# A change to a kernel

A Trainium2 kernel in raw Bass. Each change is traced through the code before it is run; then its result is given, and at the end why.

## The inputs

From the reference program:

~~~python
D_MODEL = 2048
BATCH = 1
SEQ = 256
DEPTH = 1
CHUNK = 64
D_CONV = 1024
CONV_WIDTH = 31
N_HEADS = 16
HEAD_DIM = 64
D_ATTN = N_HEADS * HEAD_DIM
IDX_HEADS = 16
IDX_DIM = 64
TOPK_MAX = 256
Q_BLOCK = 128
N_BRANCH = 2
D_FF = -(-8 * D_MODEL // (3 * 256)) * 256
EPS = 1e-6
SZ_GLU = 2 * D_CONV
SZ_IQ = IDX_HEADS * IDX_DIM
SZ_GATE = N_BRANCH * D_MODEL
OFF_1 = SZ_GLU
OFF_2 = OFF_1 + D_ATTN
OFF_3 = OFF_2 + D_ATTN
OFF_4 = OFF_3 + D_ATTN
OFF_5 = OFF_4 + SZ_IQ
OFF_6 = OFF_5 + IDX_DIM
OFF_7 = OFF_6 + IDX_HEADS
D_IN = OFF_7 + SZ_GATE
MIX_WIDTH = D_MODEL
ATTN_WIDTH = MIX_WIDTH // 2
CONV_WIDTH_2 = MIX_WIDTH - ATTN_WIDTH
N_HEADS_2 = 8
HEAD_DIM_2 = ATTN_WIDTH // N_HEADS_2
QK_DIM = HEAD_DIM_2 // 2
CONV_K = 3
D_FF_2 = ((8 * D_MODEL + 3 * 256 - 1) // (3 * 256)) * 256
N_BUCKETS = 32
MAX_DISTANCE = 128
NORM_EPS = 1e-6
SUBLN_EPS = 1e-5
IN_COLS = 3 * ATTN_WIDTH + 3 * CONV_WIDTH_2
_drawn_inputs = setup_inputs
def setup_inputs(seed=0):
    out = dict(first_inputs(seed))
    for name, value in second_inputs(seed + 1).items():
        if name != "x":
            out[name + "_2"] = value
    return out
def setup_inputs(seed=0):
    import zlib
    import numpy as np
    out = dict(_drawn_inputs(seed))
    spreads = {}
    factors = {'b_conv_ln': 5.285,
     'g_post_ffn': 2.715,
     'lambda_q2_2': 8.0,
     'lambda_k2_2': 8.0,
     'lambda_q1_2': 8.0,
     'lambda_k1_2': 8.0,
     'subln_gain_2': 2.93}
    for name, (base, spread) in spreads.items():
        noise = np.random.default_rng([zlib.crc32(name.encode()), seed]).standard_normal(out[name].shape)
        drawn = base * np.exp(spread * noise) if base else spread * noise
        out[name] = __import__('jax').numpy.asarray(drawn.astype(out[name].dtype))
    for name, factor in factors.items():
        out[name] = (out[name] * factor).astype(out[name].dtype)
    return out
~~~

## The kernel

This version passes the check below. Parts that the changes do not touch are left out, as marked.

~~~python
from collections import namedtuple
import numpy as np
import concourse.bass as bass
from concourse import mybir
T = 256
D = 2048
KW = 31
FCUT = [(0, 24), (24, 20)]
NRAW = 4
NSPL = 3
AHEAD = 2
ACTK = 24
# ... lines 13 to 16 left out
    at, out = 0, {}
# ... lines 18 to 31 left out
class Chunk:
    def __init__(self, kind, j, x, st, first, last, apart, by):
# ... lines 34 to 36 left out
        self.emptied = []
        self.before = None
class Plan:
    def __init__(self):
# ... lines 41 to 44 left out
        self.count = {"ACT": 0, "DVE": 0}
# ... lines 46 to 51 left out
    def chunk(self, kind, j, x, by, st=None, first=True, last=True, apart=False, evictions=2):
# ... lines 53 to 55 left out
        ch = Chunk(kind, j, x, st, first, last, apart, by)
        ch.before = self.last_of.get(st) if first else None
        self.chunks.append(ch)
        if last:
            for _ in range(evictions):
                self.count[by] += 1
                ch.emptied.append(self.count[by])
            self.last_of[st] = ch
        return ch
    def mm(self, ch, src, off, kt, n, k0, share=0.0):
# ... lines 66 to 85 left out
    def cols(self, ch, src, c, kgs, nkg, share=0.0):
# ... lines 87 to 90 left out
def make_plan():
# ... lines 92 to 100 left out
    for j in range(4):
        for n, c in enumerate(FIRST):
# ... lines 103 to 106 left out
            else:
                ch = p.chunk("part", (j, n), "h", "ACT" if j == 0 else "DVE", st=3 if n % 2 else 1)
# ... lines 109 to 122 left out
    for j in range(4):
        p.cols(p.chunk("attn", j, "at", "DVE"), "w_attn_out", j, range(2), 2, 0.75)
    p.here("conv")
    for j in range(4):
        p.cols(p.chunk("conv", j, "ct", "DVE"), "w_conv_out", j, range(2), 2, 0.5)
    p.here("wo")
    for j in range(4):
        p.cols(p.chunk("wo", j, "mix", "DVE", apart=j == 3), "w_o", j, range(4), 4, 0.9)
# ... lines 131 to 141 left out
    p.here("conv2")
    for j in range(2):
        p.cols(p.chunk("gatec2", j, "g0", "ACT"), "w_in_2", 8 + j, range(4), 4)
        p.cols(p.chunk("hc2", j, "g0", "DVE"), "w_in_2", 10 + j, range(4), 4)
        p.cols(p.chunk("gateb2", j, "g0", "ACT"), "w_in_2", 6 + j, range(4), 4)
    p.here("out2")
    for c in (0, 2):
# ... lines 149 to 152 left out
        for d in range(2):
            ch = p.chunk("out2c", c + d, "ct2", "DVE", st=two[d].st, first=False, apart=c + d == 3)
# ... lines 155 to 158 left out
def plan_ffn(p, layer, ext):
    for part, (f0, fn) in enumerate(FCUT):
        p.here(f"ffn{layer}{part}")
        for c in range(fn // 4):
            ch = p.chunk("gate", (layer, part, c), f"f{layer}", "ACT")
            p.cols(ch, "w_gate" + ext, f0 // 4 + c, range(4), 4)
            ch = p.chunk("up", (layer, part, c), f"f{layer}", "DVE")
            p.cols(ch, "w_up" + ext, f0 // 4 + c, range(4), 4, 0.25)
        p.here(f"down{layer}{part}")
        for j in range(4):
            ch = p.chunk("down", (layer, part, j), f"a{layer}{part}", "DVE" if part else "ACT", apart=part == 1 and j == 3)
# ... lines 170 to 177 left out
    def one(self, *step):
        self.n += 1
        assert self(*step)[1] == self.n, (step, self.n)
        return self.sem, 1
# ... lines 182 to 184 left out
    def wait_ge(self, sem, value):
        if self.passed.get(sem.name, 0) < value:
            self.passed[sem.name] = value
            self.engine.wait_ge(sem, value)
class Lane:
    def __init__(self):
        self.jobs, self.n = [], 0
    def begin(self, slot, job):
        self.n += 1
        self.jobs.append([slot, self.n, job])
    def slot(self, s):
# ... lines 196 to 201 left out
def build(nc, A):
# ... lines 203 to 212 left out
    P = make_plan()
    M = P.mark
# ... lines 215 to 230 left out
    MA = sb("MA", [2, 16])
# ... lines 232 to 235 left out
    SUMS = sb("SUMS", [60])
    WI = sb("WI", [2, 16])
    P0 = (nc.sbuf_base + 383) // 512 * 512 + 128
    def at(name, off, shape, dt=f32):
        return nc.alloc_sbuf_tensor_at(name, [128] + shape, dt, offset=P0 + off)
    qT = at("qT", 0, [8, T])
    kT = at("kT", 8192, [8, T])
# ... lines 243 to 247 left out
    GC = at("GC", 16384, [2, D])
# ... lines 249 to 254 left out
    kiT = at("kiT", 66560, [T])
    SC = at("SC", 67584, [2, T])
    MK = at("MK", 69632, [2, T])
    RB = at("RB", 41984, [8])
    RD = at("RD", 50176, [384])
    O2 = at("O2", 66560, [2, 1024])
    OH = at("OH", 71680, [384])
    PR = [PR0, at("PR1", 71680, [4, T])]
    LAMJ = at("LAMJ", 71680 + 1536, [128])
    CROW = at("CROW", 0, [D])
    LAMV = at("LAMV", 8192, [256])
    JUNK = at("JUNK", 75776, [D])
    PART = [at(f"PART{i}", o, [2, 512]) for i, o in enumerate([32768, 0, 4096, 8192, 12288, 46080])]
# ... lines 268 to 273 stand in the diff
    FO = at("FO", 50176, [2, D])
    FO2 = at("FO2", 16384, [2, D])
    GPB = at("GPB", 66560, [D])
    u2T = at("u2T", 32768, [8, 2 + T])
    BT = at("BT", 41984, [8, 256])
    CB = GT
    cv2 = GT[:, :].rearrange("p (c t) -> p c t", c=8)
    MIX = X
    RR = SUMS[:, 56:60]
    assert P0 + 75776 + 2048 * 6 <= nc.sbuf_usable_end
    bank = [nc.alloc_psum_tensor(f"bank{i}", [128, 512], f32) for i in range(6)]
    both = nc.alloc_psum_tensor("bank67", [128, 2, 512], f32)
    bank += [both[:, 0, :], both[:, 1, :]]
# ... lines 287 to 304 left out
    def tri(ap, a):
        return ap.rearrange("p (a b) -> p a b", a=a)
    def cs(j):
        return slice(j * 512, j * 512 + 512)
    def tk(t):
        return slice(t * 128, t * 128 + 128)
    def pair(ap, c):
        return ap[:, c:c + 2, :].rearrange("p a b -> p (a b)")
    S = nc.alloc_semaphore
# ... lines 314 to 318 left out
    emptied = {"ACT": S("act_emptied"), "DVE": S("dve_emptied")}
    ada_done = S("ada_done")
    def steps(name, items):
        return Steps(nc, name, items)
    R = range
# ... lines 324 to 379 left out
    res_act = [
        steps("res0_act", ["root0", "mroot0", "root1", "mroot1"]),
        steps("res1_act", ["root0", "root1", *QT, "mroot0", "mroot1"]),
        steps("res2_act", ["root0", "root1", *QT, "mroot0", "mroot1"]),
        steps("res3_act", ["root0", "root1"])]
    xx_dve = steps("xx_dve", ["mean"])
    xm_dve = steps("xm_dve", [(j, t) for j in R(4) for t in R(2)])
    mm_act = steps("mm_act", [(j, t) for j in R(4) for t in R(2)])
    part_pe = [steps(f"part{n}_pe", list(R(0, 16, 2))) for n in R(3)]
    part_act = [steps(f"part{n}_act", list(R(16))) for n in R(3)]
    m_dve = steps("m_dve", [s for c in R(0, 16, 2) for s in (("full", c), ("full", c + 1), ("lo", c))])
    g_dve = [None] + [steps(f"g{n}_dve", list(R(16))) for n in (1, 2)]
    f_items = [(p, c) for p in R(2) for c in R(FCUT[p][1] // 4)]
# ... lines 393 to 402 stand in the diff
                     + ["root", "hi0", "hi1"]) for t in R(2)]
    dif_dve = [steps(f"dif{t}_dve", [(k, g) for g in R(4) for k in
                                     ("l0", "l1", "l2", "l3", "max", "rec", "lm0", "a0", "w0", "lm1", "a1", "w1")]
                     + ["mean", "inv", "norm", "ev0", "lo0", "ev1", "lo1"]) for t in R(2)]
    c2_dve = steps("c2_dve", ["pad", *[(j, c) for c0 in (0, 4) for j in R(3) for c in R(c0, c0 + 4)], "mean", "inv",
                              *[("norm", c) for c in R(8)], *[("lo", c) for c in R(0, 8, 2)]])
    c2_act = steps("c2_act", ["sq", "root", *[("hi", c) for c in R(0, 8, 2)]])
    c2_pe = steps("c2_pe", ["sum"])
    ends = {ch.p1: ch for ch in P.chunks if ch.last}
    aparts = [ch for ch in P.chunks if ch.apart]
    final = {"wo": 0, "out2c": 2}
    last_of = dict(zip((ch.p1 for ch in aparts), range(4)))
    def chunk_of(kind, j):
        return next(ch for ch in P.chunks if ch.kind == kind and ch.j == j and ch.last)
    def empty(kind, j, t):
        ch = chunk_of(kind, j)
        return emptied[ch.by], ch.emptied[t]
# ... lines 420 to 484 left out
    def tj_ready(name, t):
        if name == "qi0":
            return empty("first0", 3, t)
        if name == "k4":
            return empty("k1", 0, t)
        if name in ("u0", "u4"):
            return u_dve(int(name == "u4"), t)
        return empty("part", (3, {"qi4": 1, "q0": 7, "q4": 8, "k0": 9}[name]), t)
    TJ_SLOT = [63, 64, 65, 66, 71, 72, 75, 76, 77, 78, 79, 80, 81, 82, 83, 91, 92]
    SEL0 = M["kiwi"] + 4
    ATT0 = M["kiwi"] + 19
    CONV0 = 78
    SUM0 = 163
    def conv_slot(n):
# ... lines 499 to 505 stand in the diff
        return 4 * (q - 2) + 3
    def dif_bank(t, k):
        return {"L0": (7, 6), "L1": (5, 5), "TR": (7, 5), "PV": (7, 6), "OT0": (7, 5), "OT1": (7, 6)}[k][t]
    def turn_slot(n, part, c):
        last = c == FCUT[part][1] // 4 - 1
        return M[f"ffn{n}{part}"] + 16 * c + 17, 4 if last else 2
    def rows_of(n, j, t):
        if n == 0:
            return empty("wo", j, t)
        if n == 2:
            return empty("out2c", j, t)
        return times[n](j, t)
    def sync(e):
# ... lines 519 to 549 left out
    def tensor(e):
        w = Waits(e)
        lane = Lane()
        def transposes(dst, src, n):
            for r in R(n):
                i = e.transpose(dst[:, r * 128:r * 128 + 128], src[:, r * 128:r * 128 + 128], ident[:, :])
            return i
        def piece(s):
# ... lines 558 to 562 left out
            if s == ch.p0 and ch.before:
                w.wait_ge(emptied[ch.before.by], ch.before.emptied[-1])
# ... lines 565 to 642 left out
        def t_job(n):
# ... lines 644 to 646 left out
            if TJ[n] == "ki":
                w.wait_ge(*empty("kiwi", 0, 0))
# ... lines 649 to 658 left out
        def select():
            w.wait_ge(*tj_act("qi4", 1))
            w.wait_ge(*tj_act("ki"))
            w.wait_ge(*empty("part", (3, 9), 1))
# ... lines 663 to 672 left out
        def attend(t):
# ... lines 674 to 677 left out
            for g in R(4):
# ... lines 679 to 684 left out
                for r in R(4):
# ... lines 686 to 688 left out
                    i = e.matmul(o, qT[base:base + 64, hh // 2, tk(t)], kT[base:base + 64, hh // 2, 0:nk],
# ... lines 690 to 699 left out
                w.wait_ge(*empty("part", (3, 6), t))
                w.wait_ge(*empty("v1", 0, t))
# ... lines 702 to 773 left out
                        m.then_inc(*part_pe[n].one(c))
        def norm_parts(n):
            for q in R(4):
                if n == 0:
                    modulated(q)
                    yield 2 if q else 1
                else:
                    gained(n, q)
                    yield 1
        def t2_job(i):
            name, j, t = TJ2[i]
            if i:
                w.wait_ge(*(gated(*TJ2[i - 1]) if TJ2[i - 1][0] == "g" else t2_act(*TJ2[i - 1])))
# ... lines 787 to 796 stand in the diff
                w.wait_ge(*empty("gateb2", j, t))
                src = stg[4 + t]
            transposes(bank[4], src, 4).then_inc(*t2_pe.one(name, j, t))
            yield 1
# ... lines 801 to 807 stand in the diff
                if g:
                    w.wait_ge(*dif_act[t]("o", g - 1))
                if t == 0:
                    w.wait_ge(*dif_act[1]("cp", g))
                elif g:
                    w.wait_ge(*dif_dve[0]("l3", g - 1))
                for r in R(4):
                    hh = 4 * g + r
                    base = 64 * (hh % 2)
                    o = b[f"L{r % 2}"][:, r // 2 * 256:r // 2 * 256 + nk]
                    i = e.matmul(o, qT[base:base + 64, hh // 2, tk(t)], kT[base:base + 64, hh // 2, 0:nk],
                                 start=True, stop=True)
                i.then_inc(*dif_pe[t].one("L", g))
# ... lines 821 to 830 left out
                for j in R(2):
                    if g >= 2 * j:
                        w.wait_ge(*empty("v2", j, 1))
# ... lines 834 to 860 left out
        w.wait_ge(*pro_act("csil", 3))
        lane.begin(GT_SLOT[0] + 1, gt_row(0))
        lane.begin(GT_SLOT[1] + 1, gt_row(1))
        lane.begin(24, bias_rows())
        for n in R(len(TJ)):
            lane.begin(TJ_SLOT[n], t_job(n))
        lane.begin(SEL0, select())
        for t in R(2):
            lane.begin(ATT0 + 5 * (t == 0), attend(t))
        lane.begin(SUM0, conv_sums())
        for j in R(4):
            for t in R(2):
                lane.begin(M["conv"] + 4 * j + 6 + t, mix_t(j, t))
# ... lines 874 to 887 stand in the diff
        def copy(dst, src, scale=1.0):
            return e.activation(dst, src, ACT.Copy, scale=scale)
        def split(p):
            src, hi, lo = piece_aps(p)
            arrived(w, P.pieces[p].unit)
            if p >= NSPL:
                w.wait_ge(pe_done, p - NSPL + 1)
            copy(hi, src).then_inc(hi_done, 1)
        def square(junk, src, out):
            return e.activation(junk, src, ACT.Square, accum_out=out)
        def evict(ch, ts=R(2)):
            for t in ts:
                B = bank[2 * ch.st + t]
                if ch.kind == "first0":
                    w.wait_ge(*summed(ch, t))
                    copy(stg[4 + t][:, :], B[:, :]).then_inc(emptied["ACT"], 1)
                elif ch.kind == "part" and ch.j[0] == 0:
# ... lines 905 to 908 left out
                    copy(PART[n - 1][:, t, :] if n < 7 else X[:, t, cs(n - 7)], B[:, :]).then_inc(emptied["ACT"], 1)
                elif ch.kind == "kiwi" and t == 0:
                    w.wait_ge(*summed(ch, t))
                    w.wait_ge(*tj_pe("qi0", 1))
                    copy(stg[4][0:80, 0:T], bank[2 * ch.st][0:80, 0:T]).then_inc(emptied["ACT"], 1)
                elif ch.kind == "k1":
                    w.wait_ge(*summed(ch, t))
                    w.wait_ge(*tj_pe("ki"))
                    copy(stg[4 + t][:, :], B[:, :]).then_inc(emptied["ACT"], 1)
                elif ch.kind == "v1":
                    w.wait_ge(*summed(ch, t))
                    copy(VV[:, t, cs(1)], B[:, :]).then_inc(emptied["ACT"], 1)
                elif ch.kind in ("ga", "gc"):
                    w.wait_ge(*summed(ch, t))
                    if ch.kind == "ga":
                        w.wait_ge(*tj_pe("k0", 1))
                        dst = MIX
                    else:
                        for u in R(2):
                            w.wait_ge(*att_pe[u]("PV", 3))
                        dst = GC
                    e.activation(dst[:, t, cs(ch.j)], B[:, :], ACT.Tanh, scale=0.5).then_inc(emptied["ACT"], 1)
                elif ch.kind in ("wo", "out2c"):
# ... lines 932 to 936 left out
                    if n == 2 and i < 6:
                        w.wait_ge(*gated("g", 1, 1))
                        w.wait_ge(*c2_dve("norm", 7))
                        w.wait_ge(*t2_pe("g", 1, 1))
# ... lines 941 to 945 left out
                    square(stg[i % 6][:, :], B[:, :], SUMS[:, 8 * n + 4 * t + ch.j:8 * n + 4 * t + ch.j + 1]).then_inc(
                        *sq_act[n].one(ch.j, t))
                elif ch.kind == "gate":
# ... lines 949 to 953 left out
                    e.activation(SG[:, t, :], B[:, :], ACT.Silu,
                                 scale=RR[:, 2 + t:3 + t] if n else 1.0).then_inc(emptied["ACT"], 1)
                elif ch.kind == "down" and ch.j[1] == 0:
# ... lines 957 to 959 left out
                    copy(FO[:, t, cs(j)], B[:, :]).then_inc(emptied["ACT"], 1)
                elif ch.kind == "down":
                    n, _, j = ch.j
                    w.wait_ge(emptied["DVE"], ch.emptied[t])
                    i = 2 * j + t
                    w.wait_ge(*f_dve[n](1, 4))
                    if n == 0:
                        w.wait_ge(*gt_pe(1, 3))
                    if i >= 6:
                        w.wait_ge(*sq_act[2 * n + 1]((i - 6) // 2, t))
                    m = 2 * n + 1
                    square(stg[i % 6][:, :], FO[:, t, cs(j)], SUMS[:, 8 * m + 4 * t + j:8 * m + 4 * t + j + 1]).then_inc(
                        *sq_act[m].one(j, t))
                elif ch.kind in ("q2", "k2", "gateb2", "gatec2"):
                    w.wait_ge(*summed(ch, t))
                    w.wait_ge(*res_dve[1](f"minv{t}"))
# ... lines 976 to 988 stand in the diff
                    w.wait_ge(*res_dve[1](f"minv{t}"))
                    e.activation(VV[:, t, cs(ch.j)], B[:, :], ACT.Identity, scale=RR[:, t:t + 1]).then_inc(
                        emptied["ACT"], 1)
        def gate_free(n, part, c):
            if c:
                w.wait_ge(*f_turn[n](part, c - 1, 15))
            elif part:
                w.wait_ge(*f_turn[n](0, FCUT[0][1] // 4 - 1, 15))
            elif n:
                w.wait_ge(*t2_pe("g", 1, 1))
                w.wait_ge(*c2_dve("lo", 6))
                w.wait_ge(*sq_act[2](3, 1))
            else:
                w.wait_ge(*part_pe[0](14))
# ... lines 1003 to 1008 left out
        def first_h(g):
            for c in HG[g]:
                w.wait_ge(*fh_dve("h", c))
                copy(HTh[:, c, :], xT[:, c, :]).then_inc(*fh_act.one(c))
            yield 1
        def bias_rows():
            w.wait_ge(*rb_pe("rows"))
            copy(RD[0:8, :], bank[5][0:8, 0:384]).then_inc(*rb_act.one("rows"))
            yield 1
        def u_tanh(j, t):
            g = PART[2 + 2 * j][:, t, :]
            w.wait_ge(*empty("part", (3, 3 + 2 * j), t))
            e.activation(g, g, ACT.Tanh, scale=0.5).then_inc(*u_act.one(j, t))
            yield 1
        def t_job(n):
            w.wait_ge(*(tj_pe("ki") if TJ[n] == "ki" else tj_pe(*TJ[n])))
            if TJ[n] == "ki":
                copy(kiT[:, :], bank[5][:, 0:T]).then_inc(*tj_act.one("ki"))
                copy(WI[:, :, :], tri(bank[5][:, T:T + 160], 2)[:, :, 64:80]).then_inc(*tj_act.one("wi"))
            else:
                name, t = TJ[n]
                dst, c0, skip = {"qi": (qiT, 0, 0), "u0": (uT, 0, KW - 1), "u4": (uT, 4, KW - 1), "q0": (qT, 0, 0),
                                 "q4": (qT, 4, 0), "k0": (kT, 0, 0), "k4": (kT, 4, 0)}.get(name, (qiT, int(name[-1]), 0))
                if name == "qi0":
                    w.wait_ge(*fh_dve("lo", 15))
                copy(dst[:, c0:c0 + 4, skip + t * 128:skip + t * 128 + 128], tri(bank[5][:, :], 4),
                     0.5 if name[0] == "u" else 1.0).then_inc(*tj_act.one(name, t))
            yield 1
        def select():
            for hp in R(8):
# ... lines 1039 to 1042 left out
                e.activation(rel[hp % 2][:, :, 0:384], both[:, :, 0:384], ACT.Relu, scale=1.0 / 32).then_inc(
                    *sel_act.one(hp))
                yield 1
        def attend(t):
            nk = 128 * (t + 1)
            bs = [bank[7]] if t == 0 else [bank[6], bank[5]]
            for g in R(4):
# ... lines 1050 to 1060 left out
                for p in R(t + 1):
                    if g:
                        w.wait_ge(*att_pe[t]("PV", g - 1))
                    copy(stg[[0, 1, 3][t + p]][:, :], bs[p][:, :]).then_inc(*att_act[t].one(f"cp{p}", g))
# ... lines 1065 to 1067 left out
                copy(ATh[:, 2 * g:2 * g + 2, tk(t)], tri(bs[0][:, 0:256], 2)).then_inc(*att_act[t].one("hi", g))
                yield 2
        def conv_products():
# ... lines 1071 to 1074 left out
            for n, (j, hf) in enumerate(TAPS):
                if ON_ACT[j]:
# ... lines 1077 to 1080 left out
                    for i in R(4):
# ... lines 1082 to 1084 left out
                        if j:
                            m = copy(PR[hf][:, i, :], src, k)
                        else:
                            m = e.activation(cv[:, c, :], src, ACT.Identity, bias=vec("bdw", c), scale=k)
                        m.then_inc(*cv_mul.one(j, hf, i))
                yield conv_slot(n + 1) - conv_slot(n)
        def conv_act():
# ... lines 1092 to 1100 left out
            for c in R(8):
                w.wait_ge(*cv_dve("norm", c // 4))
                e.activation(cv[:, c, :], cv[:, c, :], ACT.Silu, bias=vec("bln", c), scale=vec("gln", c)).then_inc(
                    *cv_act.one("silu", c))
                w.wait_ge(*cv_act("silu", c))
                copy(CTh[:, c, :], cv[:, c, :]).then_inc(*cv_act.one("hi", c))
# ... lines 1107 to 1113 left out
        def mix_t(j, t):
            w.wait_ge(*mt_pe(j, t))
            copy(HTh[:, 4 * j:4 * j + 4, tk(t)], tri(bank[6 + t][:, :], 4), 0.5).then_inc(*mt_act.one(j, t))
            yield 1
        def gt_diagonals(n):
            w.wait_ge(*ada_of((2, 5)[n], 15))
            w.wait_ge(*pro_pool("ident"))
            for j in R(4):
# ... lines 1122 to 1129 left out
                for i in R(4):
                    copy(stg[4 * n + j % 2][:, i * 128:i * 128 + 128], ident[:, :], GTC[:, n, 4 * j + i:4 * j + i + 1]).then_inc(
# ... lines 1132 to 1151 left out
        def row_squares(j, t):
# ... lines 1153 to 1157 left out
            e.activation(junk[:, 0:512], FO[:, t, cs(j)], ACT.Square, scale=D ** -0.5,
# ... lines 1159 to 1163 left out
        def xt_copy(c):
            w.wait_ge(*xt_pe(c))
            copy(pair(xT, c), bank[4 + c // 2 % 2][:, :]).then_inc(*xt_act.one(c))
# ... lines 1167 to 1185 left out
        def modulated(q):
            bs = part_banks(q)
            for i, c in enumerate(R(4 * q, 4 * q + 4, 2)):
                w.wait_ge(*part_pe[0](c))
                for j in R(2):
                    w.wait_ge(pe_done, M["ffn00"])
                    e.activation(HTh[:, c + j, :], bs[i][:, j * T:j * T + T], ACT.Identity, bias=MB[:, 1, c + j:c + j + 1],
                                 scale=MA[:, 1, c + j:c + j + 1]).then_inc(*part_act[0].one(c + j))
# ... lines 1194 to 1199 left out
        def norm_gained(n):
            gain = "g3" if n == 1 else "g4"
            for q in R(4):
                bs = part_banks(q)
                for i, c in enumerate(R(4 * q, 4 * q + 4, 2)):
                    w.wait_ge(*part_pe[n](c))
                    w.wait_ge(pe_done, (B0, B1, B2)[n] if n == 1 else M["out2"])
                    for j in R(2):
                        e.activation(HTh[:, c + j, :], bs[i][:, j * T:j * T + T], ACT.Identity,
                                     scale=vec(gain, c + j)).then_inc(*part_act[n].one(c + j))
                yield 1
            for q in R(4):
                for t in R(2):
                    res_square(n, q, t)
                if q % 2:
                    yield 1
            for t in R(2):
                root(n, RR[:, 2 * n - 2 + t:2 * n - 1 + t], res_dve[n](f"mmean{t}"), f"mroot{t}")
        def turned(n, part, c):
            w.wait_ge(*f_turn[n](part, c, 15))
            if c == 0:
                w.wait_ge(pe_done, M[f"ffn{n}{part}"])
            copy(ACTh[:, 4 * c:4 * c + 4, :], FT[:, :, :]).then_inc(*f_act[n].one(part, c))
            yield 1
# ... lines 1224 to 1231 stand in the diff
            nk = 128 * (t + 1)
            b = {k: bank[dif_bank(t, k)] for k in ("TR", "PV", "OT0", "OT1")}
            for g in R(4):
                par = g % 2
                yield 2
                w.wait_ge(*dif_dve[t]("max", g))
                for r in R(4):
                    e.activation(SS[t][:, r, 0:nk], SS[t][:, r, 0:nk], ACT.Exp, bias=att_mx[t][par][:, r:r + 1],
                                 accum_out=att_sm[t][par][:, r:r + 1]).then_inc(*dif_act[t].one(f"e{r}", g))
                yield 3
                w.wait_ge(*dif_pe[t]("TR", g))
# ... lines 1243 to 1249 stand in the diff
                w.wait_ge(*dif_pe[t]("PV", g))
                if g == 0:
                    w.wait_ge(*res_dve[1](3, 1))
                ov = O2[:, t, g * 256:g * 256 + 256]
                copy(ov, b["PV"][:, 0:256]).then_inc(*dif_act[t].one("o", g))
                w.wait_ge(*dif_act[t]("o", g))
                for r in R(2):
                    square(stg[t][:, r * 128:r * 128 + 128], ov[:, r * 128:r * 128 + 128],
                           LS[:, 8 * t + 2 * g + r:8 * t + 2 * g + r + 1]).then_inc(*dif_act[t].one(f"sq{r}", g))
                yield 3 if g < 3 else 1
            w.wait_ge(*dif_dve[t]("mean"))
            e.activation(LS[:, 8 * t:8 * t + 8], LS[:, 8 * t:8 * t + 8], ACT.Sqrt).then_inc(*dif_act[t].one("root"))
            yield 1
            for g in R(2):
                w.wait_ge(*dif_dve[t](f"ev{g}"))
                copy(ATh[:, 4 * g:4 * g + 4, tk(t)], tri(stg[t][:, :], 4)).then_inc(*dif_act[t].one(f"hi{g}"))
                yield 1
        def conv2_act():
# ... lines 1268 to 1276 left out
            for c in R(0, 8, 2):
                w.wait_ge(*c2_dve("norm", c + 1))
                copy(pair(CTh, c), cv2[:, c:c + 2, :].rearrange("p a b -> p (a b)")).then_inc(*c2_act.one("hi", c))
# ... lines 1280 to 1292 left out
        e.activation(rr1, ss1, ACT.Sqrt, bias=eps1, scale=1.0 / D).then_inc(*pro_act.one("root"))
        w.wait_ge(*pro_pool("ident"))
        w.wait_ge(*pro_dve("inv"))
        for t in R(2):
            e.activation(stg[4][:, tk(t)], ident[:, :], ACT.Identity, scale=rr1[:, t:t + 1]).then_inc(
# ... lines 1298 to 1320 left out
        for j in R(4):
            for t in R(2):
                lane.begin(M["conv"] + 4 * j + 6 + t, mix_t(j, t))
        lane.begin(M["wo"] + 4, x_again())
        lane.begin(GT_SLOT[0], gt_diagonals(0))
        lane.begin(GT_SLOT[1], gt_diagonals(1))
        for j in R(3):
            lane.begin(M["wo"] + 8 * j + 13, rows_job(j))
        for b in (B0, B1, B2, B3):
            lane.begin(b - 6, sqrt_table())
        lane.begin(B0, norm_modulated())
        lane.begin(B1, norm_gained(1))
        lane.begin(B2, norm_gained(2))
        lane.begin(M["down00"], row_load("g_post_ffn", res_dve[0](3, 1)))
        for n in R(2):
            for part, c in f_items:
                at_slot, ops = turn_slot(n, part, c)
# ... lines 1338 to 1344 stand in the diff
        lane.begin(M["out2"] + 8, row_load("norm_mix_post_2", res_dve[1](3, 1), dif_pe[0]("OT1"), dif_pe[1]("OT1")))
        lane.begin(M["down10"], row_load("norm_ffn_post_2", res_dve[2](3, 1)))
        for s in R(NP + 1):
            if s in last_of:
                for t in R(2):
                    residual(last_of[s], t)
            if s - 1 in last_of:
                lane.slot(s)
            if s == 2:
                for _ in first_h(1):
                    pass
            if s + AHEAD < NP:
                split(s + AHEAD)
            if s - 1 in ends and s - 1 not in last_of:
                evict(ends[s - 1])
            if s - 1 not in last_of:
                lane.slot(s)
    def vector(e):
        w = Waits(e)
        lane = Lane()
        M_, A_, S_ = ALU.mult, ALU.add, ALU.subtract
        def stt(dst, a, s, b, op0, op1):
            return e.scalar_tensor_tensor(dst, a, s, b, op0, op1)
# ... lines 1368 to 1380 left out
        def mod(which, j):
            js = MA[:, 1, 4 * j:4 * j + 4]
            w.wait_ge(*ada_of(which, 4 * j + 3))
            stt(js, js, 1.0, vec("g2", 4 * j, 4), A_, M_).then_inc(*ada_mod.one(which, j))
# ... lines 1385 to 1394 left out
        def first_h(g):
            js = MA[:, 0, HG[g][0]:HG[g][-1] + 1]
            w.wait_ge(*ada_of(1, HG[g][-1]))
            stt(js, js, 1.0, vec("g1", HG[g][0], len(HG[g])), A_, M_).then_inc(*first_mod.one(g))
# ... lines 1399 to 1409 left out
        def times_row(n, j, t, src):
# ... lines 1411 to 1414 left out
            if n in (0, 2):
                dst = (FO if n == 0 else FO2)[:, t, cs(j)]
                if n == 0:
                    w.wait_ge(pe_done, M["conv"])
# ... lines 1419 to 1421 left out
                e.tensor_tensor(dst, src, GPB[:, cs(j)], M_).then_inc(emptied["DVE"], 1)
# ... lines 1423 to 1429 left out
        def evict(ch, ts=R(2)):
            for t in ts:
                B = bank[2 * ch.st + t][:, :]
                if ch.kind == "part" and ch.j[0]:
# ... lines 1434 to 1436 left out
                    w.wait_ge(*empty("part", (j - 1, n), t))
                    e.tensor_tensor(VV[:, t, 0:512] if (j, n) == (3, 6) else pt, B, pt, A_).then_inc(emptied["DVE"], 1)
                elif ch.kind == "attn":
                    w.wait_ge(*summed(ch, t))
                    w.wait_ge(*empty("ga", ch.j, t))
                    stt(MIX[:, t, cs(ch.j)], MIX[:, t, cs(ch.j)], 1.0, B, A_, M_).then_inc(emptied["DVE"], 1)
                elif ch.kind == "conv":
                    w.wait_ge(*summed(ch, t))
                    w.wait_ge(*empty("gc", ch.j, t))
                    stt(GC[:, t, cs(ch.j)], GC[:, t, cs(ch.j)], 1.0, B, A_, M_).then_inc(emptied["DVE"], 1)
                    w.wait_ge(emptied["DVE"], ch.emptied[t])
                    w.wait_ge(*empty("attn", ch.j, t))
                    e.tensor_tensor(MIX[:, t, cs(ch.j)], MIX[:, t, cs(ch.j)], GC[:, t, cs(ch.j)], A_).then_inc(
                        *mix_dve.one("add", ch.j, t))
                elif ch.kind in ("wo", "out2c") and ch.j < 3:
                    times_row(final[ch.kind], ch.j, t, B)
                elif ch.kind == "up":
                    n, part, c = ch.j
                    sg = SG[:, t, :]
                    w.wait_ge(*summed(ch, t))
                    w.wait_ge(*gate_done(n, part, c, t))
                    if n:
                        w.wait_ge(*res_dve[2](f"minv{t}"))
                        m = stt(sg, B, RR[:, 2 + t:3 + t], sg, M_, M_)
                    else:
                        m = e.tensor_tensor(sg, B, sg, M_)
                    m.then_inc(emptied["DVE"], 1)
                elif ch.kind == "down" and ch.j[1]:
                    n, _, j = ch.j
                    w.wait_ge(*summed(ch, t))
                    w.wait_ge(*empty("down", (n, 0, j), t))
                    e.tensor_tensor(FO[:, t, cs(j)], B, FO[:, t, cs(j)], A_).then_inc(emptied["DVE"], 1)
                elif ch.kind == "hc2":
                    w.wait_ge(*summed(ch, t))
                    w.wait_ge(*empty("gatec2", ch.j, t))
                    stt(stg[2 + t][:, :], B, RR[:, t:t + 1], stg[2 + t][:, :], M_, M_).then_inc(emptied["DVE"], 1)
            if ch.kind == "down" and ch.j[1] and ch.j[2] < 3:
                for t in R(2):
                    w.wait_ge(emptied["DVE"], ch.emptied[t])
                    times_row(2 * ch.j[0] + 1, ch.j[2], t, FO[:, t, cs(ch.j[2])])
        def gate_done(n, part, c, t):
            return empty("gate", (n, part, c), t)
        def u_mul(j, t):
            a, g = PART[1 + 2 * j][:, t, :], PART[2 + 2 * j][:, t, :]
            w.wait_ge(*u_act(j, t))
            w.wait_ge(*empty("part", (3, 2 + 2 * j), t))
            stt(a, g, 1.0, a, A_, M_).then_inc(*u_dve.one(j, t))
            yield 1
        def two_idents():
            w.wait_ge(*tj_pe("qi0", 1))
            for r in R(2):
                e.tensor_copy(stg[4][0:64, T + 64 * r:T + 64 * r + 64], ident[0:64, 0:64]).then_inc(*two_dve.one(r))
            yield 1
        def select(t):
# ... lines 1491 to 1495 left out
            for hp in R(8):
                w.wait_ge(*sel_act(hp))
                for r in R(2):
# ... lines 1499 to 1502 left out
                    else:
                        w.wait_ge(*sd(*prev))
                        m = stt(sc, sg, WI[:, t, h:h + 1], sc, M_, A_)
# ... lines 1506 to 1521 left out
        def attend(t):
# ... lines 1523 to 1527 left out
            for g in R(4):
                par = g % 2
                w.wait_ge(*att_pe[t]("L", g))
                for r in R(4):
                    src = (bs[0], bank[5])[r % 2][:, r // 2 * 256:r // 2 * 256 + nk]
                    stt(SS[t][:, r, 0:nk], src, 0.125, MK[:, t, 0:nk], M_, A_).then_inc(*ad.one(f"l{r}", g))
# ... lines 1534 to 1543 left out
                e.tensor_tensor(tri(stg[2 + 2 * t][:, 0:256], 4), tri(bs[0][:, 0:256], 4),
# ... lines 1545 to 1547 left out
                e.tensor_tensor(ATl[:, 2 * g:2 * g + 2, tk(t)], tri(bs[0][:, 0:256], 2),
# ... lines 1549 to 1559 left out
        def conv():
            w.wait_ge(*tj_act("u4", 1))
            w.wait_ge(*cv_dve("pad"))
            for n, (j, hf) in enumerate(TAPS[2:]):
                h4 = slice(4 * hf, 4 * hf + 4)
# ... lines 1565 to 1568 left out
                else:
                    conv_before(j, hf)
                    for i in R(4):
                        c = 4 * hf + i
                        stt(cv[:, c, :], uT[:, c, j:j + T], vec("wdw", c * KW + j), cv[:, c, :], M_, A_).then_inc(
# ... lines 1574 to 1601 left out
        def mix_t(j, t):
            hs = slice(4 * j, 4 * j + 4)
            w.wait_ge(*mt_act(j, t))
            stt(HTl[:, hs, tk(t)], tri(bank[6 + t][:, :], 4), 0.5, r32(HTh[:, hs, tk(t)]), M_, S_).then_inc(
# ... lines 1606 to 1613 left out
        def add(n, q, t):
# ... lines 1615 to 1621 left out
            stt(X[:, t, cs(q)], src[:, t, cs(q)], rr_res[n][:, t:t + 1], X[:, t, cs(q)], M_, A_).then_inc(
# ... lines 1623 to 1645 left out
        def square_mean(t):
            rd, c = res_dve[0], slice(t, t + 1)
# ... lines 1648 to 1653 left out
            stt(lin[:, c], mm_sum[:, c], rr_res[0][:, c], xm_sum[:, c], M_, A_).then_inc(*rd.one(f"lin{t}"))
            w.wait_ge(*rd(f"lin{t}"))
            w.wait_ge(*xx_dve("mean"))
            stt(rr_mod[:, c], lin[:, c], rr_res[0][:, c], xx[:, c], M_, A_).then_inc(*rd.one(f"quad{t}"))
# ... lines 1658 to 1704 left out
        def norm_gained(n):
# ... lines 1706 to 1708 left out
            for q in R(4):
# ... lines 1710 to 1715 left out
                for i, c in enumerate(R(4 * q, 4 * q + 4, 2)):
                    w.wait_ge(*part_act[n](c + 1))
                    for j in R(2):
                        stt(HTl[:, c + j, :], bs[i][:, j * T:j * T + T], vec(gain, c + j), r32(HTh[:, c + j, :]), M_,
# ... lines 1720 to 1722 left out
            for t in R(2):
                mean(n, RR[:, 2 * n - 2 + t:2 * n - 1 + t], 4 + n, t, res_act[n](3, t), "m")
            for t in R(2):
                inverse(n, RR[:, 2 * n - 2 + t:2 * n - 1 + t], t, "m")
        def turned(n, part, c, ops):
            before = f_items.index((part, c)) - 1
            for t in R(2):
                w.wait_ge(*empty("up", (n, part, c), t))
# ... lines 1731 to 1735 left out
                w.wait_ge(*sq_act[2](3, 1))
            else:
                w.wait_ge(*m_dve("lo", 14))
                w.wait_ge(*sq_act[0](3, 1))
            for i in R(16):
                f, k = slice(32 * (i // 4), 32 * (i // 4) + 32), slice(32 * (i % 4), 32 * (i % 4) + 32)
                src = SG[k, :, :].rearrange("p t (b c) -> p t b c", b=4)[:, :, :, f]
                dst = FT[f, :, :].rearrange("p b (t c) -> p t b c", t=2)[:, :, :, k]
                e.transpose(dst, src).then_inc(*f_turn[n].one(part, c, i))
                if i % ops == ops - 1:
                    yield 1
            yield 1
            hs = slice(4 * c, 4 * c + 4)
# ... lines 1749 to 1754 stand in the diff
            dd = dif_dve[t]
            k0 = 128 * (1 - t)
            for g in R(4):
                par = g % 2
                rc = att_rc[t][par]
                w.wait_ge(*dif_pe[t]("L", g))
                w.wait_ge(bt_in, 16)
                for r in R(4):
                    src = b[f"L{r % 2}"][:, r // 2 * 256:r // 2 * 256 + nk]
                    stt(SS[t][:, r, 0:nk], src, 0.125, BT[:, 2 * g + r // 2, k0:k0 + nk], M_, A_).then_inc(
                        *dd.one(f"l{r}", g))
                w.wait_ge(*dd("l3", g))
                e.tensor_reduce(att_mx[t][par], SS[t][:, :, 0:nk], AX.X, ALU.max, negate=True).then_inc(*dd.one("max", g))
# ... lines 1768 to 1770 left out
                for r in R(2):
# ... lines 1772 to 1777 left out
                    stt(SS[t][:, 2 * r, 0:nk], SS[t][:, 2 * r + 1, 0:nk], rc[:, 2 * r + 1:2 * r + 2],
# ... lines 1779 to 1786 left out
            o3 = tri(O2[:, t, :], 8)
            e.tensor_tensor(o3, o3, sums.unsqueeze(2).to_broadcast([128, 8, 128]), M_).then_inc(*dd.one("norm"))
            yield 1
            for g in R(2):
                w.wait_ge(*dif_pe[t](f"OT{g}"))
                if g:
                    w.wait_ge(*dif_act[t]("hi0"))
                    w.wait_ge(*dd("lo0"))
                e.tensor_scalar(stg[t][:, :], b[f"OT{g}"][:, :], LC[:, 4:5], None, M_).then_inc(*dd.one(f"ev{g}"))
                w.wait_ge(*dif_act[t](f"hi{g}"))
                hs = slice(4 * g, 4 * g + 4)
                e.tensor_tensor(ATl[:, hs, tk(t)], tri(stg[t][:, :], 4), r32(ATh[:, hs, tk(t)]), S_).then_inc(
                    *dd.one(f"lo{g}"))
                yield 1
        def pad2():
            w.wait_ge(pe_done, B1)
# ... lines 1803 to 1810 stand in the diff
                for c in R(c0, c0 + 4):
                    k = vec("cw2", 3 * c + j)
                    src = u2T[:, c, j:j + T]
                    if j:
                        w.wait_ge(*c2_dve(j - 1, c))
                        m = stt(cv2[:, c, :], src, k, cv2[:, c, :], M_, A_)
                    else:
                        m = e.tensor_scalar(cv2[:, c, :], src, k, None, M_)
                    m.then_inc(*c2_dve.one(j, c))
                yield 1
        def gate_t(j, t):
            d = cv2[:, 4 * j:4 * j + 4, tk(t)]
            w.wait_ge(*t2_pe("g", j, t))
            w.wait_ge(*c2_dve(2, 4 * j + 3))
            e.tensor_tensor(d, tri(bank[4][:, :], 4), d, M_).then_inc(*gated.one("g", j, t))
            yield 1
        def conv2():
            w.wait_ge(*c2_pe("sum"))
            w.wait_ge(*t2_pe("u", 1, 1))
# ... lines 1830 to 1834 left out
            for c in R(8):
                stt(cv2[:, c, :], cv2[:, c, :], vec("cn2", c), stg[2][:, 0:T], M_, M_).then_inc(*c2_dve.one("norm", c))
# ... lines 1837 to 1847 left out
        lj = tri(LAMJ[:, :], 2)
# ... lines 1849 to 1861 left out
        for j in R(4):
            lane.begin(M["wo"] + 28, mod_job(4, j))
# ... lines 1864 to 1871 left out
        lane.begin(conv_slot(2) + 1, conv())
        for j in R(4):
            for t in R(2):
                lane.begin(M["conv"] + 4 * j + 6 + t, mix_t(j, t))
        lane.begin(GT_SLOT[0] + 1, scale_row(0))
        lane.begin(GT_SLOT[1] + 1, scale_row(1))
        for j in R(3):
            lane.begin(M["wo"] + 8 * j + 12, cross_job(j))
        lane.begin(B0, norm_modulated())
        lane.begin(B1, norm_gained(1))
        lane.begin(B2, norm_gained(2))
        for n in R(2):
            for part, c in f_items:
# ... lines 1885 to 1896 stand in the diff
                for t in R(2):
                    residual(last_of[s], t)
            if s - 1 in last_of:
                lane.slot(s)
            if s - 1 in ends and ends[s - 1].kind == "part":
                evict(ends[s - 1])
            if s + AHEAD < NP:
                if s >= 0:
                    for i in P.ada_at.get(s + AHEAD, ()):
                        ada(i)
                    if s == 2:
                        for _ in first_h(1):
                            pass
# ... lines 1910 to 1912 left out
            if s >= 0 and s - 1 not in last_of:
                lane.slot(s)
        for q in R(1, 4):
            add(3, q, 1)
    def gpsimd(e):
# ... lines 1918 to 1927 left out
        w.wait_ge(pe_done, M["k1"])
# ... lines 1929 to 1931 left out
        w.wait_ge(pe_done, B1)
# ... lines 1933 to 1945 left out
def arrays_of(inp):
# ... lines 1947 to 1974 left out
    a, b, c = [blocks[4 * i].copy() for i in FIRST[:3]]
# ... lines 1976 to 2001 left out
~~~

## The check

Each version is built for the chip and then run in the instruction-level simulator with its race detector on. The run must end, and the outputs must be finite and agree with the reference within bounds. A version can fail by a data race, a semaphore race, a deadlock, NaN or inf, wrong values, a read of memory that it has not written, or a refusal by the build. The simulator fills memory that was never written with NaN and refuses most reads of bytes that still belong to an earlier tile.

## Change 1, to the kernel above

~~~diff
--- before.py
+++ after.py
@@ -268,6 +268,7 @@
     rel = [at(f"rel{i}", 75776 + 4096 * i, [2, 512]) for i in range(2)]
     stg = [at(f"stg{i}", 75776 + 2048 * i, [512]) for i in range(6)]
     SG = at("SG", 75776, [2, 512])
+    STG2 = [at(f"STG2{i}", 75776 + 4096 * i, [2, 512]) for i in range(3)]
     FT = at("FT", 75776 + 4096, [4, T])
     ACTh = at("ACTh", 0, [ACTK, T], f32r)
     ACTl = at("ACTl", 24576, [ACTK, T], f32r)
@@ -393,10 +394,10 @@
     f_turn = [steps(f"f{n}_turn", [(p, c, i) for p, c in f_items for i in R(16)]) for n in R(2)]
     f_act = [steps(f"f{n}_act", f_items) for n in R(2)]
     f_dve = [steps(f"f{n}_dve", f_items) for n in R(2)]
-    TJ2 = [(n, j, t) for n in ("q", "k") for j in R(2) for t in R(2)]
-    TJ2 += [("u", 0, 0), ("u", 0, 1), ("g", 0, 0), ("g", 0, 1), ("u", 1, 0), ("u", 1, 1), ("g", 1, 0), ("g", 1, 1)]
+    TJ2 = [("g", 0, 0), ("g", 0, 1), ("u", 1, 0), ("u", 1, 1), ("g", 1, 0), ("g", 1, 1)]
+    t2_turn = steps("t2_turn", [(*x, i) for x in (("q", 0), ("q", 1), ("k", 0), ("k", 1), ("u", 0)) for i in R(16)])
     t2_pe = steps("t2_pe", TJ2)
-    t2_act = steps("t2_act", [x for x in TJ2 if x[0] != "g"])
+    t2_act = steps("t2_act", [("u", 1, 0), ("u", 1, 1)])
     gated = steps("gated_dve", [x for x in TJ2 if x[0] == "g"])
     dif_pe = [steps(f"dif{t}_pe", [(k, g) for g in R(4) for k in ("L", "TR", "PV")] + ["OT0", "OT1"]) for t in R(2)]
     dif_act = [steps(f"dif{t}_act", [(k, g) for g in R(4) for k in ("e0", "e1", "e2", "e3", "cp", "o", "sq0", "sq1")]
@@ -499,7 +500,7 @@
         return CONV0 + 4 * n // 3
     GT_SLOT = [M["conv"] + 6, M["down01"] - 2]
     B0, B1, B2, B3 = M["ffn00"], M["in2"], M["ffn10"], M["end"]
-    DIF0 = M["conv2"] - 12
+    DIF0 = M["conv2"] - 10
     def part_banks(q):
         return bank[4 + 2 * (q % 2)], bank[5 + 2 * (q % 2)]
     def part_before(n, q):
@@ -787,10 +788,7 @@
             else:
                 w.wait_ge(*g_dve[1](11))
                 w.wait_ge(*part_act[1](11))
-            if name in "qk":
-                w.wait_ge(*empty(name + "2", j, t))
-                src = stg[[0, 2, 4, 0][2 * (name == "k") + j] + t]
-            elif name == "u":
+            if name == "u":
                 w.wait_ge(*empty("hc2", j, t))
                 src = stg[2 + t]
             else:
@@ -801,7 +799,7 @@
         def differ(t):
             nk = 128 * (t + 1)
             b = {k: bank[dif_bank(t, k)] for k in ("L0", "L1", "TR", "PV", "OT0", "OT1")}
-            w.wait_ge(*t2_act("k", 1, 1))
+            w.wait_ge(*t2_turn("k", 1, 15))
             w.wait_ge(*g_dve[1](15))
             w.wait_ge(*part_act[1](15))
             for g in R(4):
@@ -874,14 +872,14 @@
         for n, b in enumerate((B0, B1, B2)):
             lane.begin(b, norm_parts(n))
         for i, (name, j, t) in enumerate(TJ2):
-            lane.begin(T2_SLOT[name] + (24 if name in "ug" else 8) * j + 1 + t, t2_job(i))
+            lane.begin(T2_SLOT[name, j] + t, t2_job(i))
         for t in R(2):
             lane.begin(DIF0 + 7 * (t == 0), differ(t))
         lane.begin(M["out2"] + 5, conv2_sum())
         for s in R(NP):
             lane.slot(s)
             piece(s)
-    T2_SLOT = {"q": B1 + 8, "k": B1 + 24, "u": M["conv2"] + 16, "g": M["conv2"] + 24}
+    T2_SLOT = {("g", 0): M["conv2"] + 28, ("u", 1): M["conv2"] + 41, ("g", 1): M["conv2"] + 49}
     def scalar(e):
         w = Waits(e)
         lane = Lane()
@@ -976,13 +974,13 @@
                     if ch.kind in "q2k2":
                         i = [0, 2, 4, 0][2 * (ch.kind == "k2") + ch.j] + t
                         if ch.kind == "k2" and ch.j == 1:
-                            w.wait_ge(*t2_pe("q", 0, t))
+                            w.wait_ge(*t2_turn("q", 0, 15))
                     elif ch.kind == "gatec2":
                         i = 2 + t
-                        w.wait_ge(*(t2_pe("u", 0, t) if ch.j else t2_pe("q", 1, t)))
+                        w.wait_ge(*(t2_turn("u", 0, 15) if ch.j else t2_turn("q", 1, 15)))
                     else:
                         i = 4 + t
-                        w.wait_ge(*(t2_pe("g", 0, t) if ch.j else t2_pe("k", 0, t)))
+                        w.wait_ge(*(t2_pe("g", 0, t) if ch.j else t2_turn("k", 0, 15)))
                     e.activation(stg[i][:, :], B[:, :], ACT.Identity, scale=RR[:, t:t + 1]).then_inc(emptied["ACT"], 1)
                 elif ch.kind == "v2":
                     w.wait_ge(*summed(ch, t))
@@ -1224,8 +1222,7 @@
         def t2_job(i):
             name, j, t = TJ2[i]
             w.wait_ge(*t2_pe(name, j, t))
-            dst, skip = {"q": (qT, 0), "k": (kT, 0), "u": (u2T, 2)}[name]
-            copy(dst[:, 4 * j:4 * j + 4, skip + t * 128:skip + t * 128 + 128], tri(bank[4][:, :], 4)).then_inc(
+            copy(u2T[:, 4 * j:4 * j + 4, 2 + t * 128:2 + t * 128 + 128], tri(bank[4][:, :], 4)).then_inc(
                 *t2_act.one(name, j, t))
             yield 1
         def differ(t):
@@ -1243,7 +1240,7 @@
                 if g:
                     w.wait_ge(*dif_act[t]("sq1", g - 1))
                 else:
-                    w.wait_ge(*t2_pe("k", 1, 1))
+                    w.wait_ge(*t2_turn("k", 1, 15))
                 n = 256 * (t + 1)
                 copy(stg[t][:, 0:n], b["TR"][:, 0:n]).then_inc(*dif_act[t].one("cp", g))
                 yield 2
@@ -1338,7 +1335,7 @@
                 lane.begin(at_slot + 16 // ops, turned(n, part, c))
         for i, (name, j, t) in enumerate(TJ2):
             if name != "g":
-                lane.begin(T2_SLOT[name] + (24 if name == "u" else 8) * j + 1 + t, t2_job(i))
+                lane.begin(T2_SLOT[name, j] + t, t2_job(i))
         for t in R(2):
             lane.begin(DIF0 + 7 * (t == 0), differ(t))
         lane.begin(M["out2"] + 3, conv2_act())
@@ -1749,6 +1746,18 @@
             w.wait_ge(*f_act[n](part, c))
             e.tensor_tensor(ACTl[:, hs, :], FT[:, :, :], r32(ACTh[:, hs, :]), S_).then_inc(*f_dve[n].one(part, c))
             yield 1
+        def turned2(name, j, ops):
+            for t in R(2):
+                w.wait_ge(*empty("hc2" if name == "u" else name + "2", j, t))
+            src2 = STG2[{("q", 0): 0, ("q", 1): 1, ("k", 0): 2, ("k", 1): 0, ("u", 0): 1}[name, j]]
+            dst, skip = {"q": (qT, 0), "k": (kT, 0), "u": (u2T, 2)}[name]
+            for i in R(16):
+                f, k = slice(32 * (i // 4), 32 * (i // 4) + 32), slice(32 * (i % 4), 32 * (i % 4) + 32)
+                a = src2[k, :, :].rearrange("p t (b c) -> p t b c", b=4)[:, :, :, f]
+                d = dst[f, 4 * j:4 * j + 4, skip:skip + T].rearrange("p b (t c) -> p t b c", t=2)[:, :, :, k]
+                e.transpose(d, a).then_inc(*t2_turn.one(name, j, i))
+                if i % ops == ops - 1:
+                    yield 1
         def differ(t):
             nk = 128 * (t + 1)
             b = {k: bank[dif_bank(t, k)] for k in ("L0", "L1", "OT0", "OT1")}
@@ -1803,8 +1812,11 @@
             e.memset(u2T[:, :, 0:2], 0.0).then_inc(*c2_dve.one("pad"))
             yield 1
         def taps(c0):
-            for t in R(2):
-                w.wait_ge(*t2_act("u", c0 // 4, t))
+            if c0:
+                for t in R(2):
+                    w.wait_ge(*t2_act("u", 1, t))
+            else:
+                w.wait_ge(*t2_turn("u", 0, 15))
             w.wait_ge(*c2_dve("pad"))
             w.wait_ge(*ada_of(5, 15))
             for j in R(3):
@@ -1885,12 +1897,15 @@
                 at_slot, ops = turn_slot(n, part, c)
                 lane.begin(at_slot, turned(n, part, c, ops))
         lane.begin(B1 + 10, pad2())
+        for name, j, slot, ops in (("q", 0, B1 + 9, 2), ("q", 1, B1 + 17, 2), ("k", 0, B1 + 25, 2), ("k", 1, B1 + 33, 4),
+                                   ("u", 0, M["conv2"] + 17, 2)):
+            lane.begin(slot, turned2(name, j, ops))
         for t in R(2):
             lane.begin(DIF0 + 7 * (t == 0), differ(t))
         for j in R(2):
-            lane.begin(M["conv2"] + 24 * j + 19, taps(4 * j))
+            lane.begin(M["conv2"] + (43 if j else 25), taps(4 * j))
             for t in R(2):
-                lane.begin(T2_SLOT["g"] + 24 * j + 1 + t, gate_t(j, t))
+                lane.begin(T2_SLOT["g", j] + t, gate_t(j, t))
         lane.begin(M["out2"] + 5, conv2())
         for s in R(-AHEAD, NP + 1):
             if s in last_of:
~~~

### Trace

1. Hunks in order.
- `STG2[i]` at 75776+4096*i, `[2,512]`, is a new view over `stg[2i]` and `stg[2i+1]`.
- `TJ2` loses q, k and ("u",0). `t2_turn` is new with 5*16 = 80 steps. `t2_act` keeps ("u",1,0) and ("u",1,1).
- `DIF0` goes from conv2-12 to conv2-10.
- PE `t2_job` loses its q/k source. PE `differ` waits on `t2_turn("k",1,15)`.
- `T2_SLOT` is keyed by (name, j): g0 +28, u1 +41, g1 +49, relative to conv2.
- ACT evictions of k2, gatec2 and gateb2 wait on `t2_turn`. ACT `t2_job` writes only `u2T`. ACT `differ` waits on the turn.
- DVE gains `turned2`. `taps(0)` waits on the turn and moves to +25. The j=0 gate jobs move.

2. Does `STG2` name the right bytes? ACT uses `i = [0,2,4,0][2*(k2)+j]+t`: q0 goes to stg0,1; q1 to stg2,3; k0 to stg4,5; k1 to stg0,1. hc2 writes `stg[2+t]`. The map is q0:0, q1:1, k0:2, k1:0, u0:1. STG2[2] starts at 83968 = 75776+2048*4, which is stg4. All five agree, and both halves are waited for by `empty(..., j, t)` for t = 0, 1.

3. Is the blockwise transpose right? Source element (p in k, t, b, column in f) goes to dst partition f, chunk 4j+b, column skip+128t+k.
- i=0: f=k=0:32.
- i=6: f=32:64, k=64:96. Feature 128b+32..63 lands on partitions 32..63 and tokens 64..95 of each t land in their columns.
- i=15: f=k=96:128.
The removed copy put bank column block b in chunk 4j+b at `skip + t*128`, so the layout is equal. Sixteen instructions of 2*4 blocks of 32x32 cover 128 partitions x 1024.

4. Is each operand legal? The Trainium skill's VectorE page says DVE transposes 32x32 blocks only; each block here is exactly that. Source and destination are SBUF float32, at most three free dims, and `c` has step 1. The `u2T` chunk stride is 258 elements instead of 256, and skip 2 means 8 bytes, aligned to 4. There is only one SBUF input, so the two-input quadrant rule does not apply.

5. Do the `t2_turn` steps issue in the asserted order? Gate plus up spans 16 slots in the ffn, so a four-group chunk is 8 pieces. q0 at B1+9 with ops 2 issues in slots 9..16, q1 in 17..24, k0 in 25..32. k1 with ops 4 issues in 33..36. u0 issues at conv2+17..24. Each follows the previous one's last operation. The values are q0=16, q1=32, k0=48, k1=64, u0=80, all from one engine. A wait on 48 cannot be met by other increments.

6. Can DVE block before producing something needed? At B1+9 it waits on q2 0, whose ACT eviction at B1+8 waits `res_dve[1](minv)`. The lines of DVE `norm_gained` that fix its yields are left out. However, ACT issues `split(B1+11)` only at slot B1+9, after that eviction. The old DVE needed such splits to go on through its slots, so minv already had to come by then. No cycle is visible.
The reverse waits:
- k2 1 evicts at B1+32 and needs 16, issued by slot 16.
- gatec2 0 at conv2+8 needs 32.
- gateb2 0 at +24 needs 48.
- gatec2 1 at +32 needs 80, issued at +24.
All producers are earlier.

7. Are staging overwrites protected? stg0,1 is rewritten by k2 1 after q0's sixteenth turn. Then ACT `differ` copies into `stg[t]` after 64, which covers k1's reads. stg2,3 is rewritten by gatec2 0 after q1 and by gatec2 1 after u0. stg4,5 is rewritten by gateb2 0 after k0, and by gateb2 1 after `t2_pe("g",0,t)`.

8. Is the first DVE write of `qT`/`kT` ordered after the previous users? Bytes 0..16384 lie in `ACTh` (0..24576), read by PE through down01. DVE waits on the q2 eviction; ACT had waited on `summed`, a later PE event. The skill's TensorE page says matmuls start and complete in program order, so those reads are over. `u2T` at 32768..41024 lies in `ACTl`, and the later hc2 sum orders that likewise. The pad columns 0:2 are disjoint from 2:258.

9. Do the readers see finished data? PE `differ` waits 64, which includes all q and k turns. DVE `taps(0)` waits 80 explicitly, so no same-engine read is left unguarded. `taps(4)` waits both `t2_act("u",1,t)`, issued by ACT at +41 and +42, and runs at +43. The later overwrite of `qT` by `ACTh` of ffn1 comes after PE's reads.

10. PSUM bank 4. Differ uses banks 5, 6 and 7, not 4. The first PE job is now ("g",0,0) at +28; with i=0 it has no predecessor. The visible else branch waits `g_dve[1](11)` and `part_act[1](11)`, which cover the last readers of bank 4 in the norm. ("g",0,1) waits `gated(g,0,0)`, ("u",1,0) waits `gated(g,0,1)`, ("u",1,1) waits `t2_act(u,1,0)`, and ("g",1,0) waits `t2_act(u,1,1)`. The chain is closed.
Differ also lost `t2_act("k",1,1)`. Its banks remain covered by `g_dve[1](15)` and `part_act[1](15)`.

11. Do gate and taps order hold? `c2_dve` lists pad, then taps of c 0..3, then 4..7. taps(0) takes +25..27, the gates +28 and +29, taps(4) +43..45, the gates +49 and +50. `gate_t` waits on PE's job of its own slot; PE at +28 needs DVE lows issued about two slots before.

12. Does the later `DIF0` overrun? ACT `differ` spends 2+3+2+3 slots per group, and 2+3+2+1 in the last. From conv2-3, four groups end near +35 and the tail near +38, while out2 begins at +48. The 7-slot offset between the two is unchanged. Parts of the PE job are left out, but ten slots remain.

13. Forecast. Remaining uncertainty is in left-out lines: an old `t2_*` step named there, or lane interleaving. Printed lines show no fault. The riskiest access is the DVE write to `qT` over `ACTh`, closed by `w.wait_ge(*empty(... name + "2", j, t))` behind `summed`. The version is expected to pass.

Verdict before the run: it passes the check (chance of passing: 86 in 100).

### Result

The version read memory that it had not written, or went out of bounds.

~~~text
RuntimeError: Attempt to read data for sbuf tensor STG20_91 (id: 74) accessed memory that's potentially conflicting with
  - stg0_84 (line 240, 
~~~

## Trying a fix

The message says that a read through `STG20`, the name of `STG2[0]`, met bytes conflicting with `stg0`, allocated through line 240, `nc.alloc_sbuf_tensor_at` in `at`; the rest is cut. `STG2` is a second set of tensors over the `stg` bytes, not a view of those tensors. In eviction `q2` 0, ACT writes `stg[0]` and `stg[1]`; then `turned2("q", 0, 2)` reads `STG2[0]`, which nothing has written, so those bytes still belong to `stg0` and `stg1`. Step 2 compared addresses only. The new `STG2` line and the read `src2 = STG2[...]` set it off. A repair must write and read each staged value that `turned2` takes through one tensor. Keeping sixteen two-half transposes needs the pair tensor, so the writers move to `STG2`. The same slip awaits `q2` 1, `k2` and `hc2`; the patch also moves both PE sources in `t2_job` to `STG2`.

~~~diff
--- before.py
+++ after.py
@@ -791,8 +791,8 @@
             if name == "u":
                 w.wait_ge(*empty("hc2", j, t))
-                src = stg[2 + t]
+                src = STG2[1][:, t, :]
             else:
                 w.wait_ge(*empty("gateb2", j, t))
-                src = stg[4 + t]
+                src = STG2[2][:, t, :]
             transposes(bank[4], src, 4).then_inc(*t2_pe.one(name, j, t))
             yield 1
@@ -982,5 +982,6 @@
                         i = 4 + t
                         w.wait_ge(*(t2_pe("g", 0, t) if ch.j else t2_turn("k", 0, 15)))
-                    e.activation(stg[i][:, :], B[:, :], ACT.Identity, scale=RR[:, t:t + 1]).then_inc(emptied["ACT"], 1)
+                    e.activation(STG2[i // 2][:, i % 2, :], B[:, :], ACT.Identity, scale=RR[:, t:t + 1]).then_inc(
+                        emptied["ACT"], 1)
                 elif ch.kind == "v2":
                     w.wait_ge(*summed(ch, t))
@@ -1467,5 +1468,5 @@
                     w.wait_ge(*summed(ch, t))
                     w.wait_ge(*empty("gatec2", ch.j, t))
-                    stt(stg[2 + t][:, :], B, RR[:, t:t + 1], stg[2 + t][:, :], M_, M_).then_inc(emptied["DVE"], 1)
+                    stt(STG2[1][:, t, :], B, RR[:, t:t + 1], STG2[1][:, t, :], M_, M_).then_inc(emptied["DVE"], 1)
             if ch.kind == "down" and ch.j[1] and ch.j[2] < 3:
                 for t in R(2):
~~~

Every q, k, u and gate value is now written and read through the same `STG2` tensor at the same addresses, while `differ` and the squares still write `stg` before reading it. `i // 2` and `i % 2` name the old halves. No step count, wait or space total changes. The remaining risk is a left-out reader of the staged values through `stg`, or an ordering fault that the refused read hid, since the run stopped at the first turn. A pass is likely. Chance of passing: 82 in 100.

The patched version passed the check.

The pass confirms that staging the values through `STG2` satisfies the check; the patched version was not run on a chip. Addresses, values, waits and counts are as before, so the patch quiets the check and gives up nothing of the change. In `t2_job` the u source takes the name that the `stt` of `hc2` writes, the other source the name that the activation writes. "The run stopped at the first turn" is likely only, since the message names no turn. No hunk was run alone.

## Why change 1 failed

The rule that decides the case is the check's own: it "refuses most reads of bytes that still belong to an earlier tile". Bytes belong to the tensor through which they were last written, whatever other tensor covers the address. Before the change, PE read these values as `stg[...]`, the name their writers used.

No hardware hazard is removed. On a chip, by the code's addresses and the waits on `empty(name + "2", j, t)`, the turns would read the evicted values; that is not run.

The trace in hindsight. Step 2 went wrong. It asked "does `STG2` name the right bytes?", computed that 83968 is `stg4`, and closed on equal addresses and the two waits. It never asked under which name the bytes had been written, although the check as stated refuses most reads of bytes that still belong to an earlier tile. `SG` in the passing kernel shows the consistent form: ACT writes it with Silu, DVE updates it, and `turned` transposes out of `SG`, all under one name.

Step 13 ranked the write to `qT` as the riskiest access, although a write of that kind takes over the bytes. The risky one was the read of `STG2`. Its sentence "Printed lines show no fault" was false too, since the write through `stg[i]` and the read through `STG2` are both printed. The patched version changes only these names, and it passes.

Step 12 holds. Ten slots for each of three groups and eight for the last give 38 slots, so from conv2-3 the groups end at +35, and the three yields of the tail bring the end to +38; the margin of ten stands.

To carry over. When a change adds a second fixed-address tensor over bytes that an existing tensor covers, check for each read of those bytes, through the new name or the old, that the last write to them before it went through that same tensor, not only that addresses and waits agree.
